# Transformer block: convolution mixer, feed-forward, sparse and cross attention, expert layer

A Trainium2 kernel in raw Bass, and a series of changes to it. Each change is traced through the code, then its result is given.

Weights stream by DMA into the eight slots of `ring`; each load is queued with the chunk it replaces in its slot. `ahead` splits each weight unit of up to 1024 columns into a high part in `HI` and a remainder in `LO`, three places in rotation, and `exact` multiplies the parts on TensorE in three matmuls. ScalarE and VectorE evacuate the PSUM banks that `take` hands out in rotation, and `bank_free`, `unit_free` and `op_free` keep the tokens that a later writer waits for. Each `do` appends an instruction to one engine's queue with explicit semaphore waits and, unless `signal` is false, returns a token of semaphore and count. The conditioning vectors come from `ada`, which multiplies the conditioning column by streamed weights and adds a bias row by matmul.

## The inputs

The reference program's inputs, by name, type and shape:

~~~text
x: float32 [1, 256, 1024]
c: float32 [1, 1024]
ada_w: float32 [1, 1024, 6144]
ada_b: float32 [1, 6144]
norm1_g: float32 [1, 1024]
w_in: float32 [1, 1024, 2048]
b_in: float32 [1, 2048]
a_ln_g: float32 [1, 512]
a_ln_b: float32 [1, 512]
a_spatial_w: float32 [1, 8, 128, 128]
a_spatial_b: float32 [1, 8, 128]
b_conv_w: float32 [1, 31, 512]
b_conv_b: float32 [1, 512]
b_gn_g: float32 [1, 512]
b_gn_b: float32 [1, 512]
out_norm_a_g: float32 [1, 512]
out_norm_b_g: float32 [1, 512]
w_out: float32 [1, 1024, 1024]
norm2_g: float32 [1, 1024]
w_ffn_in: float32 [1, 1024, 5632]
w_ffn_out: float32 [1, 2816, 1024]
ada_f_w: float32 [1024, 2048]
ada_f_b: float32 [2048]
norm_f_g: float32 [1024]
mem_2: float32 [1, 256, 1024]
mix_norm_2: float32 [1, 1024]
w_in_2: float32 [1, 1024, 2632]
pool_w_2: float32 [1, 4, 128, 128]
pool_scale_2: float32 [1, 512]
q_norm_2: float32 [1, 64]
k_norm_2: float32 [1, 64]
idx_k_norm_2: float32 [1, 64]
w_out_2: float32 [1, 1024, 1024]
xattn_norm_2: float32 [1, 1024]
mem_norm_2: float32 [1, 1024]
xattn_wq_2: float32 [1, 1024, 512]
xattn_wkv_2: float32 [1, 1024, 1024]
xattn_q_norm_2: float32 [1, 128]
xattn_k_norm_2: float32 [1, 128]
xattn_wo_2: float32 [1, 512, 1024]
ffn_norm_2: float32 [1, 1024]
router_group_w_2: float32 [1, 1024, 4]
router_group_b_2: float32 [1, 4]
router_expert_w_2: float32 [1, 1024, 32]
router_expert_b_2: float32 [1, 32]
expert_w_gate_2: float32 [1, 4, 8, 1024, 256]
expert_w_up_2: float32 [1, 4, 8, 1024, 256]
expert_w_down_2: float32 [1, 4, 8, 256, 1024]
~~~

## The kernel

This version passes the check below. Parts that the changes do not touch are left out, as marked.

~~~python
from contextlib import ExitStack
import numpy as np
import concourse.bass as bass
from concourse import mybir
F32 = mybir.dt.float32
F32R = mybir.dt.float32r
ALU = mybir.AluOpType
ACT = mybir.ActivationFunctionType
AX = mybir.AxisListType
P = 128
NT = 2
D = 1024
EPS = 1e-6
TAPS = 31
DFF = 2816
NZ = 2632
SLOTS = 8
UNITS = 3
CAP = 64
NEXP = 32
FILL = -1.0e38
TAKEN = -3.0e38
class Engine:
    def __init__(self, sem):
        self.sem, self.count, self.items = sem, 0, []
    def do(self, fn, *args, after=(), signal=True, **kw):
        if signal:
            self.count += 1
        if len(args) == 1 and isinstance(args[0], ByRound):
            args = args[0].args
        self.items.append((fn, args, kw, flat(after), signal))
        return (self.sem, self.count) if signal else None
    def dma(self, fn, dst, src, sem, after=()):
        self.items.append((fn, (dst, src), {}, flat(after), sem))
    def last(self):
        return (self.sem, self.count)
# ... lines 37 to 62 left out
def flat(tokens):
    if tokens is None:
        return []
    if isinstance(tokens, tuple) and len(tokens) == 2 and isinstance(tokens[1], int):
        return [tokens]
    return [t for part in tokens for t in flat(part)]
class ByRound:
    def __init__(self, args):
        self.args = args
class Chunk:
    def __init__(self, view, token):
        self.view, self.ready, self.free = view, token, None
def bc(ap, axis, shape):
    return ap.unsqueeze(axis).to_broadcast(shape)
class Unit:
    def __init__(self, chunk, view, last):
        self.chunk, self.view, self.last = chunk, view, last
        self.hi = self.lo = self.ready = None
def build(nc, A, out):
    ctx = ExitStack()
    with ctx:
        def sb(name, shape, dt=F32, where=ctx):
            return where.enter_context(nc.sbuf_tensor(name, shape, dt))
        def sem(name):
            return ctx.enter_context(nc.semaphore(name))
        ring = sb("ring", [P, SLOTS, 2048])
        X = sb("X", [P, NT, D])
        XN = sb("XN", [P, NT, D])
        ident = sb("ident", [P, P])
        ones = sb("ones", [P, P])
        Z = sb("Z", [P, NT, NZ])
        SR = sb("SR", [P, 2, 8, 256])
        QT = sb("QT", [P, 4, 256])
        KT = sb("KT", [P, 4, 256])
        PT = sb("PT", [P, 8, 2, P])
        YT = sb("YT", [P, 8, 256])
        KM = sb("KM", [P, 4, 256])
        VM = sb("VM", [P, NT, 512])
# ... lines 101 to 109 left out
        AH = sb("AH", [P, 8, 256], F32R, first)
        AL = sb("AL", [P, 8, 256], F32R, first)
        HI = sb("HI", [P, UNITS, 1024], F32R, first)
        LO = sb("LO", [P, UNITS, 1024], F32R, first)
        ah = sb("ATH", [P, 2, 256], F32R, first)
        al = sb("ATL", [P, 2, 256], F32R, first)
        CN = sb("CN", [P, 3, 512], F32, first)
        JK = sb("JK", [P, 512], F32, first)
        KI = XN[:, 1, 0:256]
# ... lines 119 to 129 left out
        ps = [ctx.enter_context(nc.psum_tensor(f"ps{i}", [P, 512], F32)) for i in range(8)]
# ... lines 131 to 138 left out
        turn = [0]
        def take(banks=range(8)):
            banks = list(banks)
            turn[0] += 1
            return banks[turn[0] % len(banks)]
        def load(*parts):
            s = slot_turn[0] % len(slots)
            slot_turn[0] += 1
            dmas = [(dst(slots[s]), src) for dst, src in parts]
            slot_count[s] += 16 * len(dmas)
            c = Chunk(slots[s], (slot_sem[s], slot_count[s]))
            stream.append((slot_last[s], dmas, s))
            slot_last[s] = c
            return c
        def kn(k, n):
            return lambda s: s[:, 0:k * n].rearrange("p (k n) -> p k n", k=k)
        def rows8(w, c0, n, k0, nk):
            return (kn(nk, n), w.rearrange("(p k) n -> p k n", p=P)[:, k0:k0 + nk, c0:c0 + n])
        def rows128(w, c0, n, k0, nk):
            return (kn(nk, n), w.rearrange("(k p) n -> p k n", p=P)[:, k0:k0 + nk, c0:c0 + n])
        def half(w, n, kh, rows=rows8):
            return load(rows(w, 512 * n, 512, 4 * kh, 4))
        small = []
        def const(dst, src, s):
            small.append((dst, src, s))
        def vop(fn, *args, after=(), chain=True, **kw):
            own = v.last() if chain and v.count else None
            return v.do(fn, *args, after=[own, after], **kw)
        def aop(fn, *args, after=(), chain=True, **kw):
            own = a.last() if chain and a.count else None
            return a.do(fn, *args, after=[own, after], **kw)
        def gop(fn, *args, after=(), chain=True, **kw):
            own = g.last() if chain and g.count else None
            return g.do(fn, *args, after=[own, after], **kw)
# ... lines 173 to 214 left out
        def rstd(dst, src, n, after):
            vop(ts, dst, src, 1.0 / n, EPS, ALU.mult, ALU.add, after=after)
            t = aop(act, dst, dst, ACT.Sqrt, after=v.last(), chain=False)
            return vop(nc.vector.reciprocal, dst, dst, after=t)
        ss_free = [None]
        def squares(t, n, after):
            return aop(act, JK[:, :], X[:, t, 512 * n:512 * n + 512], ACT.Square,
                       accum_out=ss[:, t, n:n + 1], after=[after, ss_free[0]])
        def row_scale():
            vop(tt, rs[:, :], ss[:, :, 0], ss[:, :, 1], ALU.add, after=a.last())
            ss_free[0] = v.last()
            return rstd(rs[:, :], rs[:, :], D, None)
        def scaled(ready):
            out_ = []
            for t in range(NT):
                if t:
                    out_.append(aop(act, XN[:, t, :], X[:, t, :], ACT.Copy, scale=rs[:, t:t + 1],
                                    after=[ready], chain=False))
                else:
                    out_.append(vop(ts, XN[:, t, :], X[:, t, :], rs[:, t:t + 1], None, ALU.mult, after=ready,
                                    chain=False))
            return out_
        def turn_in(src, ready, cols=lambda k: slice(k, D, 8), kks=range(4), banks=range(8)):
            jobs = []
            for kk in kks:
                b = take(banks)
                for k in (2 * kk, 2 * kk + 1):
                    for t in range(NT):
                        last = k % 2 == 1 and t == 1
                        tok = pe.do(tr, ps[b][:, (k % 2) * 256 + t * P:(k % 2) * 256 + (t + 1) * P],
                                    src(t)[:, cols(k)], ident[:, :], signal=last,
                                    after=[ready[t] if isinstance(ready, list) else ready, t_id, bank_free[b]])
                jobs.append((kk, b, tok))
            return jobs
        cols128 = lambda k: slice(P * k, P * k + P)
        def turn_out(jobs, dst, scale, shift, after, engine="both"):
            done = {}
            for kk, b, tok in jobs:
                these = []
                for k in (2 * kk, 2 * kk + 1):
                    src = ps[b][:, (k % 2) * 256:(k % 2) * 256 + 256]
                    on_act = engine == "act" or (engine == "both" and kk % 2)
                    w = [tok, after]
                    if on_act:
                        if shift is None:
                            these.append(aop(act, dst[:, k, :], src, ACT.Copy, scale=scale[:, k:k + 1],
                                             after=w, chain=False))
                        else:
                            these.append(aop(act, dst[:, k, :], src, ACT.Identity, scale=scale[:, k:k + 1],
                                             bias=shift[:, k:k + 1], after=w, chain=False))
                    elif shift is None:
                        these.append(vop(ts, dst[:, k, :], src, scale[:, k:k + 1], None, ALU.mult,
                                         after=w, chain=False))
                    else:
                        these.append(vop(ts, dst[:, k, :], src, scale[:, k:k + 1], shift[:, k:k + 1],
                                         ALU.mult, ALU.add, after=w, chain=False))
                bank_free[b] = these
                done[kk] = these
            return done
        op_free = [None]
        def split(src, done, kks=range(4)):
            ready = {}
            for kk in kks:
                ks = slice(2 * kk, 2 * kk + 2)
                t1 = aop(act, AH[:, ks, :], src[:, ks, :], ACT.Copy, after=[done[kk], op_free[0]], chain=False)
                t2 = vop(tt, AL[:, ks, :], src[:, ks, :], AH[:, ks, :].bitcast(F32), ALU.subtract,
                         after=[t1, op_free[0]], chain=False)
                ready[2 * kk] = ready[2 * kk + 1] = [t1, t2]
            return ready
        units = []
        n_split, n_used = [0], [0]
        unit_free = [None] * UNITS
        def cut(chunk, n):
            out_ = []
            for i in range(0, n, 1024):
                w = min(1024, n - i)
                out_.append(Unit(chunk, chunk.view[:, i:i + w], i + w >= n))
            units.extend(out_)
            return out_
        def ahead(unit, m=UNITS - 1):
            if unit is not None:
                n_used[0] = units.index(unit) + 1
            upto = n_used[0] - 1 + m
            while n_split[0] <= min(upto, len(units) - 1):
                u = units[n_split[0]]
                i = n_split[0] % UNITS
                w = u.view.shape[1]
                u.index = i
                u.hi, u.lo = HI[:, i, 0:w], LO[:, i, 0:w]
                t1 = aop(act, u.hi, u.view, ACT.Copy, after=[u.chunk.ready, unit_free[i]], chain=False)
                u.ready = vop(tt, u.lo, u.view, u.hi.bitcast(F32), ALU.subtract, after=[t1, unit_free[i]],
                              chain=False)
                if u.last:
                    u.chunk.free = u.ready
                n_split[0] += 1
        def exact(dst, lh, ll, rh, rl, start, stop, after, signal=False):
            pe.do(mm, dst, lh, rh, start=start, stop=False, signal=False, after=after)
            pe.do(mm, dst, lh, rl, start=False, stop=False, signal=False)
            return pe.do(mm, dst, ll, rh, start=False, stop=stop, signal=signal)
        def declare(w, ns, rows, nk=8, k0=0):
            out_ = []
            for n in ns:
                us = []
                for kh in range(nk // 4):
                    c = load(rows(w, 512 * n, 512, k0 + 4 * kh, 4))
                    us += cut(c, 2048)
                out_.append((n, us))
            return out_
        def project(strips, ready, evac, bias=None, background=None, k0=0, banks=range(8)):
            for n, us in strips:
                bb = [take(banks), take(banks)]
                if bias is not None:
                    for t in range(NT):
                        pe.do(mm, ps[bb[t]][:, :], ones[0:1, :], bias.view[0:1, 512 * n:512 * n + 512], start=True,
                              stop=False, signal=False, after=[bias.ready, t_one, bank_free[bb[t]]])
                for i, u in enumerate(us):
                    ahead(u)
                    for t in range(NT):
                        for j in range(2):
                            k = 2 * i + j
                            last = i == len(us) - 1 and j == 1
                            x = slice(512 * j, 512 * j + 512)
                            tok = exact(ps[bb[t]][:, :], AH[:, k0 + k, P * t:P * t + P], AL[:, k0 + k, P * t:P * t + P],
                                        u.hi[:, x], u.lo[:, x], k == 0 and bias is None, last,
                                        [ready[k0 + k], u.ready, bank_free[bb[t]]], signal=last or (t == 1 and j == 1))
                        if i == len(us) - 1:
                            evac_tok = tok
                            if t == 0:
                                first_tok = tok
                    unit_free[u.index] = tok
                    if background is not None:
                        next(background, None)
                for t in range(NT):
                    bank_free[bb[t]] = evac(n, t, bb[t], (first_tok, evac_tok)[t])
            op_free[0] = tok
            return tok
# ... lines 351 to 354 left out
        MX = cm.view[:, 0:2048].rearrange("p (t d) -> p t d", t=2)
        HM = PT[:, :, :, :].rearrange("p a b c -> p (a b c)").rearrange("p (k n) -> p k n", k=8)
# ... lines 357 to 369 left out
        rstd(mst[:, 4:6], mst[:, 4:6], D, None)
        t_mx = [aop(act, MX[:, 0, :], MX[:, 0, :], ACT.Copy, scale=mst[:, 4:5], after=v.last(), chain=False),
                vop(ts, MX[:, 1, :], MX[:, 1, :], mst[:, 5:6], None, ALU.mult)]
        jobs = turn_in(lambda t: MX[:, t, :], t_mx)
        cm.free = jobs[-1][2]
        t_mT = split(HM, turn_out(jobs, HM, gcol[:, 4, :], None, c1))
        KS = Z[:, :, 0:512]
        ahead(None, 3)
        def kv_out(n, t, b, tok):
            if n == 0:
                for h in range(4):
                    aop(act, JK[:, P * h:P * h + P], ps[b][:, P * h:P * h + P], ACT.Square,
                        accum_out=mst[:, 8 + 4 * t + h:9 + 4 * t + h], after=[tok], chain=(h == 0))
                return aop(act, KS[:, t, :], ps[b][:, :], ACT.Copy, after=tok, chain=False)
            return aop(act, VM[:, t, :], ps[b][:, :], ACT.Copy, after=tok, chain=False)
        jobs = turn_in(lambda t: XN[:, t, :], t_xn)
        XT = SR[:, 0, :, :]
        t_xt = []
        for kk, b, tok in jobs:
            t1 = vop(copy, XT[:, 2 * kk:2 * kk + 2, :], ps[b][:, :].rearrange("p (k n) -> p k n", k=2), after=tok,
                     chain=False)
            bank_free[b] = t1
            t_xt.append(t1)
        t_xnfree = jobs[-1][2]
        project(kv_strips[0:1], t_mT, kv_out)
# ... lines 395 to 401 left out
        def heads_turned(src, ready, dst, scale):
            for hh in range(2):
                b = take()
                for h in (2 * hh, 2 * hh + 1):
                    for t in range(NT):
                        tok = pe.do(tr, ps[b][:, (h % 2) * 256 + t * P:(h % 2) * 256 + t * P + P],
                                    src[:, t, P * h:P * h + P], ident[:, :], signal=(h % 2 == 1 and t == 1),
                                    after=[ready, bank_free[b]])
                bank_free[b] = aop(act, dst[:, 2 * hh:2 * hh + 2, :], ps[b][:, :].rearrange("p (h n) -> p h n", h=2),
                                   ACT.Copy, scale=scale, after=[tok, c3], chain=False)
            return a.last(), tok
        t_km, t_kst = heads_turned(KS, t_ks, KM, xqk[:, 1:2])
        t_sil = aop(act, ccol[:, :], ccol[:, :], ACT.Silu, after=c1)
        t_cr = vop(copy, cr[:, :, :], bc(ccol[:, :], 2, [P, 8, 32]), after=t_sil)
        def ada_load(w, bias, q):
            row = load((lambda s: s[0:1, 0:2048], bias[:, 2048 * q:2048 * q + 2048]))
            return row, [[half(w, 4 * q + j, kh) for j in range(4)] for kh in range(2)]
        def ada(loaded, dst, dst_free):
            b = take()
            row, css = loaded
            for j in range(4):
                row.free = pe.do(mm, ps[b][32 * j:32 * j + 32, :], ones[0:1, 0:32], row.view[0:1, 512 * j:512 * j + 512],
                                 start=True, stop=False, after=[row.ready, t_one, bank_free[b]])
            for kh in range(2):
                cs = css[kh]
                for k in range(4):
                    for j in range(4):
                        last = kh == 1 and k == 3
                        tok = pe.do(mm, ps[b][32 * j:32 * j + 32, :], cr[:, 4 * kh + k, :],
                                    cs[j].view[:, k * 512:(k + 1) * 512], start=False, stop=last,
                                    signal=(k == 3), after=[t_cr, cs[j].ready])
                        if k == 3:
                            cs[j].free = tok
            t = aop(act, CN[:, dst, :], ps[b][:, :], ACT.Copy, after=[tok, dst_free], chain=False)
            bank_free[b] = t
            return t
        def columns(q, j0, ready, dst, free=None):
            b = take()
            for h in range(2):
                r = 32 * (j0 + h)
                for k in range(8):
                    tok = pe.do(mm, ps[b][64 * h:64 * h + 64, k:k + 1], CN[r:r + 1, q, k:512:8],
                                ones[r:r + 1, 0:1], start=True, stop=True, signal=(k == 7),
                                after=[ready, bank_free[b]])
            t = aop(act, colv[:, dst, :], ps[b][:, 0:8], ACT.Copy, after=[tok, free], chain=False)
            bank_free[b] = t
            return t
        def spread(q, j0, ready, n):
            b = take()
            r = 32 * (j0 + n)
            tok = pe.do(mm, ps[b][:, :], ones[r:r + 1, :], CN[r:r + 1, q, :], start=True, stop=True,
                        after=[ready, bank_free[b]])
            return b, tok
        def modscale(dst, sc, gi, after):
            return vop(stt, colv[:, dst, :], colv[:, sc, :], 1.0, gcol[:, gi, :], ALU.add, ALU.mult, after=after)
# ... lines 457 to 468 left out
        BC = XN[:, :, :].rearrange("p t (a n) -> p (t a) n", n=512)
# ... lines 470 to 474 left out
        U = Zf[:, 0:1024].rearrange("p (t n) -> p t n", t=2)
        V = Zf[:, 1024:2048].rearrange("p (t n) -> p t n", t=2)
        Y = Zf[:, 2048:4096].rearrange("p (t n) -> p t n", t=2)
        TM = Zf[:, 4096:5120].rearrange("p (t n) -> p t n", t=2)
        YC = flat2(SR[:, 0, :, :])[:, 0:4 * 286].rearrange("p (c n) -> p c n", c=4)
        CV = flat2(SR[:, 1, :, :])[:, 0:1024].rearrange("p (c n) -> p c n", c=4)
        SG = flat2(SR[:, 1, :, :])[:, 1024:2048].rearrange("p (c n) -> p c n", c=4)
# ... lines 482 to 492 left out
        WT = flat2(KT[:, :, :]).rearrange("p (h s) -> p h s", h=8)
        t_wT = []
        for hh in range(2):
            b = take()
            for h in range(4):
                tok = pe.do(tr, ps[b][:, h * P:(h + 1) * P], wsv[:, 4 * hh + h, :], ident[:, :],
                            signal=(h == 3), after=[t_ws, bank_free[b]])
            t = aop(act, WT[:, 4 * hh:4 * hh + 4, :], ps[b][:, :].rearrange("p (h s) -> p h s", h=4), ACT.Copy,
                    after=tok, chain=False)
            bank_free[b] = t
            t_wT.append(t)
        t_u = {}
        def in_out(n, t, b, tok):
            t_u[n, t] = aop(act, (U, V)[n][:, t, :], ps[b][:, :], ACT.Gelu, after=[tok, t_kst], chain=False)
            return t_u[n, t]
        bb = [take() for _ in range(4)]
        for i, (n, us) in enumerate(in_strips[2:4]):
            pass
        project([in_strips[0], in_strips[1]], t_op, in_out, bias=brow)
        brow.free = op_free[0]
        for dst, src, s in bcs:
            a.dma(nc.scalar.dma_start, dst, src, s, after=t_xnfree)
        t_y = []
        bb = [take() for _ in range(4)]
        toks = {}
        for i, (n, us) in enumerate(in_strips[2:4]):
            for q, u in enumerate(us):
                ahead(u)
                for ct in range(4):
                    for j in range(2):
                        k = 2 * q + j
                        x = slice(512 * j + P * ct, 512 * j + P * ct + P)
                        tok = exact(ps[bb[ct]][:, 256 * i:256 * i + 256], u.hi[:, x], u.lo[:, x], AH[:, k, :],
                                    AL[:, k, :], k == 0, k == 7, [t_op[k], u.ready, bank_free[bb[ct]]],
                                    signal=(j == 1))
                    toks[i, ct] = tok
# ... lines 529 to 538 left out
        prev = [None] * 4
        def taps(lo, hi):
            for j in range(lo, hi):
                for ct in range(4):
# ... lines 543 to 611 left out
        for t in range(NT):
            vop(tt, Y[:, t, 512:1024], Y[:, t, 512:1024], BC[:, 3, :], ALU.add, chain=(t == 0))
            aop(act, Y[:, t, 512:1024], Y[:, t, 512:1024], ACT.Silu, after=v.last(), chain=False)
        t_bcfree = v.last()
        for t in range(NT):
            aop(act, JK[:, :], Y[:, t, 512:1024], ACT.Square, accum_out=st2[:, 2 + t:3 + t])
        rstd(st2[:, 4:8], st2[:, 0:4], 512, a.last())
        for t in range(NT):
            for i in range(2):
                vop(ts, Y[:, t, 512 * i:512 * i + 512], Y[:, t, 512 * i:512 * i + 512],
                    st2[:, 4 + 2 * i + t:5 + 2 * i + t], None, ALU.mult, chain=(t == 0 and i == 0))
        ahead(None, 3)
        jobs = turn_in(lambda t: Y[:, t, :], v.last())
        t_op = split(YT, turn_out(jobs, YT, gcol[:, 6, :], None, [c1, c2, t_ytfree]))
        GA = flat2(SR[:, 1, 0:4, :])
        GB = flat2(SR[:, 1, 4:8, :])
        def spread_into(dst, q, j0, ready, free):
            for n in range(2):
                b, tok = spread(q, j0, ready, n)
                d = dst[:, 512 * n:512 * n + 512]
                bank_free[b] = aop(act, d, ps[b][:, :], ACT.Copy, after=[tok, free], chain=False)
            return a.last()
        def gated(gate, ready):
            def out_(n, t, b, tok):
                xs = X[:, t, 512 * n:512 * n + 512]
                t1 = vop(tt, TM[:, t, :], ps[b][:, :], gate[:, 512 * n:512 * n + 512], ALU.mult, after=[tok, ready])
                vop(tt, xs, TM[:, t, :], xs, ALU.add)
                squares(t, n, v.last())
                return t1
            return out_
        def added(stats=True):
            def out_(n, t, b, tok):
                xs = X[:, t, 512 * n:512 * n + 512]
                t1 = vop(tt, xs, ps[b][:, :], xs, ALU.add, after=tok)
                if stats:
                    squares(t, n, t1)
                return t1
            return out_
        t_ga = spread_into(GA, 1, 0, t_q1, [prev, t_cvfree])
        t_gb = spread_into(GB, 2, 2, t_q2, [t_y])
        project(out_strips, t_op, gated(GA, [t_ga]))
        w_fi = A["w_ffn_in"].rearrange("o k n -> (o k) n")
        w_fo = A["w_ffn_out"].rearrange("o k n -> (o k) n")
        def ffn_units(i):
            cg = load(rows8(w_fi, 256 * i, 256, 0, 8))
            cu = load(rows8(w_fi, DFF + 256 * i, 256, 0, 8))
            co = load((kn(2, D), w_fo[256 * i:256 * i + 256, :].rearrange("(j p) n -> p j n", p=P)))
            gu = cut(cg, 2048) + cut(cu, 2048)
            return gu, co
        t_m2 = modscale(4, 3, 1, [t_sc2])
        t_r = row_scale()
        t_xn = scaled([t_r, t_bcfree, g.last()])
        pend_units = ffn_units(0)
        ahead(None, 3)
        jobs = turn_in(lambda t: XN[:, t, :], t_xn)
        t_op = split(YT, turn_out(jobs, YT, colv[:, 4, :], colv[:, 2, :], [t_m2, t_sh2]))
        ATf = SR[:, 0, 0:2, :]
        SGf = SR[:, 0, 2:4, :]
        at_free = [None] * 2
        NF = DFF // P
        def ffn_out(f, u, ready):
            for t in range(NT):
                for n in range(2):
                    b = 4 + 2 * t + n
                    tok = exact(ps[b][:, :], ah[:, f % 2, P * t:P * t + P], al[:, f % 2, P * t:P * t + P],
                                u.hi[:, 512 * n:512 * n + 512], u.lo[:, 512 * n:512 * n + 512], f == 0, f == NF - 1,
                                [ready, u.ready, bank_free[b] if f == 0 else None], signal=(n == 1))
            at_free[f % 2] = tok
            unit_free[u.index] = tok
            return tok
        pend = []
        for i in range(DFF // 256):
            gu, co = pend_units
            mine, pend = pend, []
            bb = [take(range(4)), take(range(4))]
            for h in range(2):
                for q in range(2):
                    u = gu[2 * h + q]
                    ahead(u, 1)
                    for j in range(2):
                        b = bb[j]
                        for kk in range(4):
                            k = 4 * q + kk
                            x = slice(256 * kk + P * j, 256 * kk + P * j + P)
                            tok = exact(ps[b][:, 256 * h:256 * h + 256], u.hi[:, x], u.lo[:, x], AH[:, k, :],
                                        AL[:, k, :], k == 0, k == 7, [t_op[k], u.ready, bank_free[b]],
                                        signal=(kk == 3))
                        if h == 1 and q == 1:
                            f = 2 * i + j
                            t1 = aop(act, SGf[:, j, :], ps[b][:, 0:256], ACT.Silu, after=[tok, v.last()], chain=False)
                            t2 = vop(tt, ATf[:, j, :], SGf[:, j, :], ps[b][:, 256:512], ALU.mult,
                                     after=[t1], chain=False)
                            bank_free[b] = t2
                            t3 = aop(act, ah[:, j, :], ATf[:, j, :], ACT.Copy, after=[t2, at_free[j]], chain=False)
                            t4 = vop(tt, al[:, j, :], ATf[:, j, :], ah[:, j, :].bitcast(F32), ALU.subtract,
                                     after=[t3, at_free[j]], chain=False)
                            pend.append((f, t4))
                    unit_free[u.index] = tok
                    if h == 0 and q == 1 and mine:
                        pass
            ou = cut(co, 2048)
            if i + 1 < DFF // 256:
                pend_units = ffn_units(i + 1)
            ahead(ou[0], 1)
            for j in range(2):
                ahead(ou[j], 1)
                f, t4 = pend[j]
                tok = ffn_out(f, ou[j], t4)
        op_free[0] = tok
        for n in range(2):
            for t in range(NT):
                b = 4 + 2 * t + n
                bank_free[b] = gated(GB, [t_gb])(n, t, b, tok)
        nfg = load((lambda s: s[:, 0:D], A["norm_f_g"].rearrange("(o d) -> o d", o=1).to_broadcast([P, D])))
        w2 = A["w_in_2"].rearrange("o k n -> (o k) n")
        s_qi = declare(w2, [4], rows128)
        ckw = load(rows128(w2, 2560, NZ - 2560, 0, 8))
        u_kw = cut(ckw, 8 * (NZ - 2560))
        s_q = declare(w2, [1], rows128)
        for n in range(2):
            b, tok = spread(0, 2, t_q3, n)
            bank_free[b] = vop(stt, GA[:, 512 * n:512 * n + 512], ps[b][:, :], 1.0,
                               nfg.view[:, 512 * n:512 * n + 512], ALU.add, ALU.mult, after=[tok, nfg.ready],
                               chain=(n == 0))
        nfg.free = v.last()
        t_gb = spread_into(GB, 0, 0, t_q3, v.last())
        row_scale()
        for t in range(NT):
            vop(stt, X[:, t, :], X[:, t, :], rs[:, t:t + 1], GA, ALU.mult, ALU.mult, chain=(t == 0))
        for t in range(NT):
            vop(tt, X[:, t, :], X[:, t, :], GB, ALU.add, after=t_gb, chain=(t == 0))
            for n in range(2):
                squares(t, n, v.last())
        t_x = v.last()
        ahead(None, 3)
        jobs = turn_in(lambda t: X[:, t, :], t_x, cols=cols128)
        t_op = split(YT, turn_out(jobs, YT, gcol[:, 2, :], None, c3))
        t_rs = row_scale()
        t_z = {}
        zl = v.last()
        def z_out(n, t, b, tok):
            t_z[n, t] = aop(act, Z[:, t, 512 * n:512 * n + 512], ps[b][:, :], ACT.Copy, scale=rs[:, t:t + 1],
                            after=[tok, t_rs, zl], chain=False)
            return t_z[n, t]
        cg = mst_tables = None
        RT = CN[:, :, :].rearrange("p a n -> p (a n)")
        CG = RT[:, 0:384].rearrange("p (i t d) -> p i t d", i=3, t=2)
        SN = RT[:, 384:768].rearrange("p (i t d) -> p i t d", i=3, t=2)
        for i in range(3):
            hb = bc(hn[:, i, :], 1, [P, NT, 64])
            gop(nc.gpsimd.tensor_tensor, CG[:, i], rope[:, 0, :, :], hb, ALU.mult,
                after=[c3, a.last(), v.last(), pe.last()])
            for lo, hi in ((0, 32), (32, 0)):
                gop(nc.gpsimd.tensor_tensor, SN[:, i, :, lo:lo + 32], rope[:, 1, :, lo:lo + 32],
                    bc(hn[:, i, hi:hi + 32], 1, [P, NT, 32]), ALU.mult)
        t_tab = g.last()
        SC = SR[:, 0, :, :]
        RS = SR[:, 1, :, :]
# ... lines 770 to 800 left out
        def chainof(*gens):
            for x in gens:
                yield from x
        def mark(name, box):
            box[name] = v.last()
            yield
# ... lines 807 to 846 left out
        QI = YT[:, 4:8, :]
# ... lines 848 to 856 left out
        SX = XN[:, 0, :].rearrange("p (a t n) -> p a t n", a=2, t=2)
# ... lines 858 to 868 left out
        for t in range(NT):
            W = P * (t + 1)
            R_ = (R0, R1)[t]
# ... lines 872 to 878 left out
        def index_scores():
            last = [None, None]
            for h in range(8):
                for t in range(NT):
                    W = P * (t + 1)
                    R_ = (R0, R1)[t]
# ... lines 885 to 893 left out
            for t in range(NT):
                W = P * (t + 1)
                last[t] = vop(nc.vector.memset, SX[0:64, 0, t, W - 64:W], FILL, after=last[t], chain=False)
            for r in range(8):
                for t in range(NT):
                    W = P * (t + 1)
                    last[t] = vop(nc.vector.max, st[:, 48 + 8 * t:56 + 8 * t], SX[:, 0, t, 0:W], after=last[t],
                                  chain=False)
                for t in range(NT):
                    W = P * (t + 1)
# ... lines 904 to 907 left out
            for t in range(NT):
                W = P * (t + 1)
# ... lines 910 to 920 left out
        MT = SR[:, 1, 4:8, :]
# ... lines 922 to 954 left out
        O = XN[:, 1, :].rearrange("p (t n) -> p t n", t=2)
        BK = [0, 1, 2, 3, 4, 5]
        def softmax_start(t, nh, W, ready):
            SC_, o = SCs[t], 32 * t
            vop(red, st[:, o:o + nh], SC_[:, 0:nh, 0:W], AX.X, ALU.max, after=ready)
            vop(ts, st[:, o + 8:o + 8 + nh], st[:, o:o + nh], -1.0, None, ALU.mult)
            for h in range(nh):
                t_e = aop(act, SC_[:, h, 0:W], SC_[:, h, 0:W], ACT.Exp, bias=st[:, o + 8 + h:o + 9 + h],
                          accum_out=st[:, o + 16 + h:o + 17 + h], after=v.last(), chain=False)
            return t_e
        def softmax_end(t, nh, t_e, nk, values, vready, dst, ob, PT_, free):
            SC_, o = SCs[t], 32 * t
            vop(nc.vector.reciprocal, st[:, o + 24:o + 24 + nh], st[:, o + 16:o + 16 + nh], after=t_e)
            per = 4 // nk
            t_p = []
            for h0 in range(0, nh, per):
                b = take(BK)
                for i in range(per):
                    for kt in range(nk):
                        last = i == per - 1 and kt == nk - 1
                        tok = pe.do(tr, ps[b][:, P * (i * nk + kt):P * (i * nk + kt) + P],
                                    SC_[:, h0 + i, P * kt:P * kt + P], ident[:, :], signal=last,
                                    after=[t_e, bank_free[b]])
                src = ps[b][:, :].rearrange("p (i k n) -> p i k n", i=per, k=nk)
                w = [tok, free]
                if (h0 // per) % 2:
                    t1 = vop(copy, PT_[:, h0:h0 + per, 0:nk, :], src, after=w, chain=False)
                else:
                    t1 = aop(act, PT_[:, h0:h0 + per, 0:nk, :], src, ACT.Copy, after=w, chain=False)
                bank_free[b] = t1
                t_p += [t1] * per
            dv = 512 // nh
            for h in range(nh):
                for kt in range(nk):
                    tok = pe.do(mm, ps[ob][:, dv * h:dv * h + dv], PT_[:, h, kt, :], values(kt, h), start=(kt == 0),
                                stop=(kt == nk - 1), signal=(h == nh - 1 and kt == nk - 1),
                                after=[t_p[h], vready, bank_free[ob]])
            t1 = vop(tt, dst.rearrange("p (h d) -> p h d", h=nh),
                     ps[ob][:, :].rearrange("p (h d) -> p h d", h=nh), bc(st[:, o + 24:o + 24 + nh], 2, [P, nh, dv]),
                     ALU.mult, after=[tok])
            bank_free[ob] = t1
            return t1, tok
# ... lines 997 to 1007 left out
        for t in range(NT):
            W = P * (t + 1)
            for quad in range(2):
                bb, tok = pair_scores(t, W, QT, lambda par, h, w: KT[64 * par:64 * par + 64, h // 2, 0:w],
                                      [t_qT, t_kT], quad, BK)
                for par in range(2):
                    src = ps[bb[par]][:, :].rearrange("p (i n) -> p i n", i=2)[:, :, 0:W]
                    dst = SCs[t][:, 4 * quad + par:4 * quad + par + 3:2, 0:W]
                    bank_free[bb[par]] = vop(stt, dst, src, 0.125, bc(SX[:, 1, t, 0:W], 1, [P, 2, W]),
                                             ALU.mult, ALU.add, after=[tok, t_sel, tok2, box["k"]],
                                             chain=(quad == 0 and par == 0))
            t_e.append(softmax_start(t, 8, W, v.last()))
        ahead(None, 3)
        t_o = []
        for t in range(NT):
            t1, tok = softmax_end(t, 8, t_e[t], t + 1, lambda kt, h: Z[:, kt, 1536 + 64 * h:1600 + 64 * h],
                                  [t_z[3, 0], t_z[3, 1]], O[:, t, :], 6 + t, PTs[t], [t_sel, t_tab])
            t_o.append(t1)
        t_pv = tok
        t1, t_otr = turn_rows(4, t_o)
        t_op = split(YT, {2: t1, 3: t1}, kks=(2, 3))
        project(s_attn, t_op, added(), k0=4)
        s_wq = declare(A["xattn_wq_2"].rearrange("o k n -> (o k) n"), [0], rows128)
        s_wo = declare(A["xattn_wo_2"].rearrange("o k n -> (o k) n"), [0, 1], rows128, nk=4)
        t_x = v.last()
        ahead(None, 3)
        jobs = turn_in(lambda t: X[:, t, :], t_x, cols=cols128)
        t_op = split(YT, turn_out(jobs, YT, gcol[:, 3, :], None, c3))
        t_rs = row_scale()
        QS = Z[:, :, 0:512]
        def q_out(n, t, b, tok):
            t1 = aop(act, QS[:, t, :], ps[b][:, :], ACT.Copy, scale=rs[:, t:t + 1], after=[tok, t_rs], chain=False)
            for h in range(4):
                aop(act, JK[:, P * h:P * h + P], QS[:, t, P * h:P * h + P], ACT.Square,
                    accum_out=st2[:, 4 * t + h:4 * t + h + 1], after=[t1], chain=(h == 0))
            return t1
        project(s_wq, t_op, q_out)
        rstd(st2[:, 0:8], st2[:, 0:8], P, a.last())
        for t in range(NT):
# ... lines 1047 to 1050 left out
        for t in range(NT):
            for hh in range(2):
                b = take(BK)
                for i in range(2):
                    h = 2 * hh + i
                    tok = pe.do(mm, ps[b][:, 256 * i:256 * i + 256], QT[:, h, P * t:P * t + P], KM[:, h, :],
                                start=True, stop=True, signal=(i == 1), after=[t_qk, t_km, bank_free[b]])
                bank_free[b] = vop(ts, SCs[t][:, 2 * hh:2 * hh + 2, :], ps[b][:, :].rearrange("p (h n) -> p h n", h=2),
                                   float(P ** -0.5), None, ALU.mult, after=[tok, t_pv], chain=(hh == 0))
            t_e.append(softmax_start(t, 4, 256, v.last()))
        ahead(None, 3)
        t_o = []
        for t in range(NT):
            t1, tok = softmax_end(t, 4, t_e[t], 2, lambda kt, h: VM[:, kt, P * h:P * h + P], t_vm,
                                  O[:, t, :], 6 + t, PTx[t], [t_pv, t_otr])
            t_o.append(t1)
        t1, t_otr = turn_rows(0, t_o)
        t_op = split(YT, {0: t1, 1: t1}, kks=(0, 1))
        project(s_wo, t_op, added())
        t_first = [pe.last(), v.last(), a.last(), g.last()]
        first.close()
        more_slots = ctx.enter_context(nc.sbuf_tensor("ring2", [P, 6, 2048], F32))
        for i in range(6):
            slots.append(more_slots[:, i, :])
            slot_last[SLOTS + i] = Chunk(None, None)
            slot_last[SLOTS + i].free = t_first
        slot_turn[0] = slot_turn[0] % SLOTS
        t_xw = v.last()
        HT = YT
# ... lines 1080 to 1084 left out
        R = PT[:, :, :, :].rearrange("p a b c -> p (a b c)")
# ... lines 1086 to 1096 left out
        L = small_tile(2, 36)
# ... lines 1098 to 1121 left out
        def first_max(x, n, mx, tmp, onehot):
            vop(red, mx, x, AX.X, ALU.max)
            vop(tt, tmp, x, bc(mx, 2, [P, 2, n]), ALU.is_equal)
            vop(tt, tmp, tmp, bc(desc[:, 0:n], 1, [P, 2, n]), ALU.mult)
            vop(red, s2, tmp, AX.X, ALU.max)
            vop(tt, onehot, tmp, bc(s2, 2, [P, 2, n]), ALU.is_equal)
        LG, LE = L[:, :, 0:4], L[:, :, 4:36]
# ... lines 1129 to 1166 left out
        XG = [Zf[:, 0:4096].rearrange("p (k n) -> p k n", k=8)]
        D8 = QT[:, :, :].rearrange("p a b -> p (a b)").rearrange("p (t n) -> p t n", t=2)
        G8 = KT[:, :, :].rearrange("p a b -> p (a b)").rearrange("p (t n) -> p t n", t=2)
        DT = [KM, VM[:, :, :].rearrange("p t n -> p (t n)").rearrange("p (q n) -> p q n", q=4)]
        HID = [YT[:, i, :] for i in range(2)]
        SIL = [YT[:, 2 + i, :] for i in range(2)]
        HDT = [YT[:, 4 + i, :] for i in range(2)]
        YS = [SR[:, 1, 4 * i:4 * i + 4, :].rearrange("p a b -> p (a b)") for i in range(2)]
# ... lines 1175 to 1191 left out
        B_H, B_Y, B_M = [0], [1, 2], [3]
# ... lines 1193 to 1283 left out
        W = {}
# ... lines 1285 to 1324 left out
        def lvop(fn, *args, after=(), **kw):
            return lv.do(fn, *args, after=[lv.last() if lv.count else None, after], **kw)
# ... lines 1327 to 1378 left out
        def more(eng):
            eng.wait_ge(*t_most)
            return eng.value_load(most[0:1, 0:1], min_val=0, max_val=256)
# ... lines 1382 to 1404 left out
        def _(pool):
            g.emit(pool)
            with pool.If(more(pool) > CAP):
                pool.wait_ge(s_go, 1)
                for sm in (lp.sem, lv.sem, la.sem, s_w):
                    pool.sem_inc(sm, 1)
        @block.scalar
        def _(eng):
            for dst, src, s in small:
                eng.dma_start(dst, src, allow_slow_non_contiguous=True).then_inc(s, 16)
            a.emit(eng)
            with eng.If(more(eng) > CAP):
                with eng.Fori(0, NEXP) as i:
                    la.emit_round(eng, i, per_round)
        @block.vector
        def _(dve):
            v.emit(dve)
            with dve.If(more(dve) > CAP):
                with dve.Fori(0, NEXP) as i:
                    lv.emit_round(dve, i, per_round)
        @block.tensor
        def _(te):
            pe.emit(te)
            with te.If(more(te) > CAP):
                with te.Fori(0, NEXP) as i:
                    lp.emit_round(te, i, per_round)
_INS = ['x', 'c', 'ada_w', 'ada_b', 'norm1_g', 'w_in', 'b_in', 'a_ln_g', 'a_ln_b', 'a_spatial_w', 'a_spatial_b',
# ... lines 1432 to 1448 left out
def kernel(**inputs):
# ... lines 1450 to 1456 left out
    for name in _INS + sorted(tables):
        arr = _np.ascontiguousarray(inputs[name] if name in inputs else tables[name])
        arrays[f"in_{name}_dram"] = arr
        args[name] = nc.dram_tensor(f"in_{name}_dram", arr.shape, _mybir.dt.from_np(arr.dtype),
# ... lines 1461 to 1464 left out
    out = nc.dram_tensor("out_0_dram", (1, 256, 1024), _mybir.dt.from_np(_np.dtype("float32")),
# ... lines 1466 to 1470 left out
~~~

## The check

Each version is built for the chip and then run in the instruction-level simulator with its race detector on. The run must end, and the outputs must be finite and agree with the reference within bounds. A version can fail by a data race (a PSUM bank conflict among them), a semaphore race, a deadlock, NaN or inf, wrong values, a read of memory that it has not written, or a refusal by the build. The simulator fills memory that was never written with NaN and refuses most reads of bytes that still belong to an earlier tile.

## Change 1, to the kernel above

~~~diff
--- before.py
+++ after.py
@@ -743,7 +743,7 @@
             for n in range(2):
                 squares(t, n, v.last())
         t_x = v.last()
-        ahead(None, 3)
+        ahead(None, 2)
         jobs = turn_in(lambda t: X[:, t, :], t_x, cols=cols128)
         t_op = split(YT, turn_out(jobs, YT, gcol[:, 2, :], None, c3))
         t_rs = row_scale()
@@ -1017,7 +1017,7 @@
                                              ALU.mult, ALU.add, after=[tok, t_sel, tok2, box["k"]],
                                              chain=(quad == 0 and par == 0))
             t_e.append(softmax_start(t, 8, W, v.last()))
-        ahead(None, 3)
+        ahead(None, 2)
         t_o = []
         for t in range(NT):
             t1, tok = softmax_end(t, 8, t_e[t], t + 1, lambda kt, h: Z[:, kt, 1536 + 64 * h:1600 + 64 * h],
~~~

This change lowers the count passed to `ahead(None, ...)` from 3 to 2 before the transposes of `X` for the `w_in_2` projections and before the first pair of `softmax_end` calls. Two things are to be checked: whether every unit has its `u.ready` set by a later `ahead` before a matmul names it, and whether the later splits wait on nothing queued behind them.

The FFN loop ends with `ahead(ou[j], 1)`, which leaves `n_used[0]` at n, one past the last unit used. `upto = n_used[0] - 1 + m` with m = 2 then splits n and n + 1, the first two of the four units of `s_qi`. `project` opens every unit with `ahead(u)`; for unit n that gives `upto` n + 2, the three units that a count of 3 names. Before `project(s_attn, t_op, added(), k0=4)` the sum is identical, and `ahead(u)` stands in front of the `exact` that reads `u.hi`. Each `u.ready` is set before use.

The postponed split of n + 2 writes the place of n - 1, since `UNITS` is 3. `unit_free[u.index] = tok` was stored when the matmuls of n - 1 were queued, in front of those of n. For `s_qi`, unit n + 2 opens the second chunk; eight loads back lies the gate chunk of FFN pair 9, freed by a split already queued. `softmax_end` names no unit and no chunk, so nothing there waits for a split that now stands behind it.

Verdict: it passes the check.

Result: the version passed the check.

## Change 2, on top of change 1

~~~diff
--- before.py
+++ after.py
@@ -292,9 +292,7 @@
             units.extend(out_)
             return out_
         def ahead(unit, m=UNITS - 1):
-            if unit is not None:
-                n_used[0] = units.index(unit) + 1
-            upto = n_used[0] - 1 + m
+            upto = units.index(unit) + m if unit is not None else n_split[0] + m - 1
             while n_split[0] <= min(upto, len(units) - 1):
                 u = units[n_split[0]]
                 i = n_split[0] % UNITS
@@ -374,7 +372,7 @@
         cm.free = jobs[-1][2]
         t_mT = split(HM, turn_out(jobs, HM, gcol[:, 4, :], None, c1))
         KS = Z[:, :, 0:512]
-        ahead(None, 3)
+        ahead(None, 2)
         def kv_out(n, t, b, tok):
             if n == 0:
                 for h in range(4):
@@ -743,7 +741,7 @@
             for n in range(2):
                 squares(t, n, v.last())
         t_x = v.last()
-        ahead(None, 2)
+        ahead(None, 3)
         jobs = turn_in(lambda t: X[:, t, :], t_x, cols=cols128)
         t_op = split(YT, turn_out(jobs, YT, gcol[:, 2, :], None, c3))
         t_rs = row_scale()
@@ -1017,7 +1015,7 @@
                                              ALU.mult, ALU.add, after=[tok, t_sel, tok2, box["k"]],
                                              chain=(quad == 0 and par == 0))
             t_e.append(softmax_start(t, 8, W, v.last()))
-        ahead(None, 2)
+        ahead(None, 3)
         t_o = []
         for t in range(NT):
             t1, tok = softmax_end(t, 8, t_e[t], t + 1, lambda kt, h: Z[:, kt, 1536 + 64 * h:1600 + 64 * h],
~~~

This change makes `ahead(None, m)` count `m` units from `n_split` rather than from the last unit used, and adjusts three of the counts passed to it. Two things are to be checked: whether each `units` entry already occupying its place in `HI` and `LO` has its matmuls recorded in `unit_free` before that place is split again, and whether each unit is split before `project` reads it.

`i = n_split[0] % UNITS` gives three places. Number the four units of `s_wq` 0 to 3; `s_wo`, with `nk=4`, has one chunk of two units for each of two strips, 4 to 7. In `project(s_wq, t_op, q_out)` the call for unit 3 has `upto` 5, so 4 and 5 are split and the count stands at 6.

The `ahead(None, 3)` after `softmax_start(t, 4, 256, v.last())` now has `upto` 6 + 3 - 1 = 8 and splits both 6 and 7. Unit 6 takes the place of unit 3, whose matmuls are recorded. Unit 7 takes the place of unit 4, which no matmul has read. `unit_free` there still holds the token of unit 1, so nothing stops the overwrite.

As for the second place, `ahead(u)` always reaches `u` itself, so every unit is split before `project` reads it. The `u.ready` of unit 4 only marks its first filling, though. Strip 0 of `s_wo` multiplies k = 0 and 1 by the weights of strip 1, k = 2 and 3, and columns 0 to 511 of `X` receive wrong sums.

Verdict: it gives wrong values.

Result: the version gave wrong values.

~~~text
output 0 (1, 256, 1024): relative error 8.113e-01 (under 2e-2 is asked for); farthest at (0, 253, 416): -18.62942123413086 for 43.73363494873047
~~~

## Change 3, on top of change 1

~~~diff
--- before.py
+++ after.py
@@ -282,7 +282,7 @@
                 ready[2 * kk] = ready[2 * kk + 1] = [t1, t2]
             return ready
         units = []
-        n_split, n_used = [0], [0]
+        n_split = [0]
         unit_free = [None] * UNITS
         def cut(chunk, n):
             out_ = []
@@ -292,9 +292,7 @@
             units.extend(out_)
             return out_
         def ahead(unit, m=UNITS - 1):
-            if unit is not None:
-                n_used[0] = units.index(unit) + 1
-            upto = n_used[0] - 1 + m
+            upto = units.index(unit) + m if unit is not None else n_split[0] + m - 1
             while n_split[0] <= min(upto, len(units) - 1):
                 u = units[n_split[0]]
                 i = n_split[0] % UNITS
@@ -374,7 +372,7 @@
         cm.free = jobs[-1][2]
         t_mT = split(HM, turn_out(jobs, HM, gcol[:, 4, :], None, c1))
         KS = Z[:, :, 0:512]
-        ahead(None, 3)
+        ahead(None, 2)
         def kv_out(n, t, b, tok):
             if n == 0:
                 for h in range(4):
@@ -420,8 +418,8 @@
             b = take()
             row, css = loaded
             for j in range(4):
-                row.free = pe.do(mm, ps[b][32 * j:32 * j + 32, :], ones[0:1, 0:32], row.view[0:1, 512 * j:512 * j + 512],
-                                 start=True, stop=False, after=[row.ready, t_one, bank_free[b]])
+                pe.do(mm, ps[b][32 * j:32 * j + 32, :], ones[0:1, 0:32], row.view[0:1, 512 * j:512 * j + 512],
+                      start=True, stop=False, signal=False, after=[row.ready, t_one, bank_free[b]])
             for kh in range(2):
                 cs = css[kh]
                 for k in range(4):
@@ -432,6 +430,7 @@
                                     signal=(k == 3), after=[t_cr, cs[j].ready])
                         if k == 3:
                             cs[j].free = tok
+            row.free = tok
             t = aop(act, CN[:, dst, :], ps[b][:, :], ACT.Copy, after=[tok, dst_free], chain=False)
             bank_free[b] = t
             return t
@@ -620,7 +619,7 @@
             for i in range(2):
                 vop(ts, Y[:, t, 512 * i:512 * i + 512], Y[:, t, 512 * i:512 * i + 512],
                     st2[:, 4 + 2 * i + t:5 + 2 * i + t], None, ALU.mult, chain=(t == 0 and i == 0))
-        ahead(None, 3)
+        ahead(None, 2)
         jobs = turn_in(lambda t: Y[:, t, :], v.last())
         t_op = split(YT, turn_out(jobs, YT, gcol[:, 6, :], None, [c1, c2, t_ytfree]))
         GA = flat2(SR[:, 1, 0:4, :])
@@ -1030,7 +1029,7 @@
         s_wq = declare(A["xattn_wq_2"].rearrange("o k n -> (o k) n"), [0], rows128)
         s_wo = declare(A["xattn_wo_2"].rearrange("o k n -> (o k) n"), [0, 1], rows128, nk=4)
         t_x = v.last()
-        ahead(None, 3)
+        ahead(None, 2)
         jobs = turn_in(lambda t: X[:, t, :], t_x, cols=cols128)
         t_op = split(YT, turn_out(jobs, YT, gcol[:, 3, :], None, c3))
         t_rs = row_scale()
@@ -1058,7 +1057,7 @@
                 bank_free[b] = vop(ts, SCs[t][:, 2 * hh:2 * hh + 2, :], ps[b][:, :].rearrange("p (h n) -> p h n", h=2),
                                    float(P ** -0.5), None, ALU.mult, after=[tok, t_pv], chain=(hh == 0))
             t_e.append(softmax_start(t, 4, 256, v.last()))
-        ahead(None, 3)
+        ahead(None, 2)
         t_o = []
         for t in range(NT):
             t1, tok = softmax_end(t, 4, t_e[t], 2, lambda kt, h: VM[:, kt, P * h:P * h + P], t_vm,
~~~

This change counts `ahead(None, m)` from `n_split`, lowers several counts to 2, and makes `ada`'s bias matmuls unsignalled, with `row.free` set to the last weight matmul. Two things are to be checked: whether every chunk in `css` can be loaded before `row.free` is signalled, and whether no `HI`/`LO` place is split again before its previous unit's matmuls have set `unit_free`.

One `ada_load` makes nine loads, `row` and then eight halves, and `slots` has eight entries while `ada` runs. The last half, `css[1][3]`, reuses the slot of `row`, and `load` queues it with `slot_last[s]`, so it starts only after `row.free`. The bias matmuls now return no token, and `row.free` is `tok` of kh = 1, k = 3, j = 3. On PE's queue, where MATMULs start in program order, kh = 1, k = 0, j = 3 stands twelve earlier and waits for `css[1][3]` to land. The load needs the final matmul, which needs the blocked one, which needs the load: a closed circle.

The second place is also broken. With `s_wq` as units 0 to 3 and `s_wo` as 4 to 7, `n_split[0]` is 6 after `project(s_wq, t_op, q_out)`. `ahead(None, 2)` splits 6 and 7, and 7 overwrites unit 4 before its matmuls. PE never gets that far: `ada` fills `CN`, which `spread_into(GA, 1, 0, t_q1, [prev, t_cvfree])` reads long before `project(s_wo, t_op, added())`. The deadlock is met first.

Verdict: it deadlocks.

Result: the version deadlocked.

~~~text
DeadlockException: Deadlock detected!
simulate(): machine quiescent with 52 timeline(s) still parked — deadlock:
  core 0 I-1759: parked on SemWait { wait: SyncWait { sync_type: semaphore, id: 102, ant_name: Some("s_act"), wait_mode: sem_ge_imm, wait_value: Some(47), wait_reg: None }, receive_overhead_ns: 7 }
  core 0 I-1761: parked on DeviceAcquire { device: Engine { engine: DVE, component: WAIT_STAGE }, role: OTHER, parts: DeviceParts { mask: 65535, mode: 0 } }
  core 0 I-1762: parked on DeviceAcquire { device: Engine { engine: DVE, component: WAIT_STAGE }, role: OTHER, parts: DeviceParts { mask: 65535, mode: 0 } }
  core 0 I-1763: parked on DeviceAcquire { device: Engine { engine: DVE, component: WAIT_STAGE }, role: OTHER, parts: DeviceParts { mask: 65535, mode: 0 } }
[cut]
~~~

## Change 4, to the kernel above

~~~diff
--- before.py
+++ after.py
@@ -253,7 +253,7 @@
                 these = []
                 for k in (2 * kk, 2 * kk + 1):
                     src = ps[b][:, (k % 2) * 256:(k % 2) * 256 + 256]
-                    on_act = engine == "act" or (engine == "both" and kk % 2)
+                    on_act = engine == "act" or (engine == "both" and k % 2)
                     w = [tok, after]
                     if on_act:
                         if shift is None:
~~~

This change makes `turn_out`, with engine "both", choose between ScalarE and VectorE by `k` instead of `kk`, so each bank's two halves are evacuated by different engines. Two things are to be checked: whether the `chain=False` reads of the two halves of one bank `ps[b]` are kept from colliding, and whether every consumer of `done[kk]` and `bank_free[b]` waits for both engines' tokens.

`turn_in` writes k = 2kk to columns 0 to 255 and k = 2kk + 1 to columns 256 to 511 of one `ps[b]`, 512 fp32 values or 2048 bytes, a single bank. In `turn_out` the even k now goes to `vop(ts, ...)` and the odd k to `aop(act, ...)`, each over all 128 partitions. Both carry `chain=False` and the same `w = [tok, after]`. In `turn_out(jobs, HM, gcol[:, 4, :], None, c1)` these are the transposes' token and `c1`; neither reader names the other's token, so VectorE and ScalarE may read the bank together.

The Trainium skill (PSUM — Partial Sum Buffer) counts two engines in one bank and quadrant as a collision, reads against reads and disjoint columns included; the hardware does not arbitrate, and the data can come back wrong.

The second place is sound. `these` collects both tokens, `bank_free[b]` and `done[kk]` both hold that list, and `flat` expands it into two waits. `split` waits for `done[kk]`, and the next `turn_in` for `bank_free[b]`. The unordered pair of reads is the fault.

Verdict: it fails with a data race.

Result: the version failed with a data race.

~~~text
PsumBankConflict: PSUM bank conflict (core 0): DVE READ(ps1) and the earlier Activation READ(ps1) both use PSUM bank 1, partitions 0-31, and nothing orders them: the earlier instruction is Activation instruction #40 and engine DVE is only synchronized with Activation instructions through #39. Two engines may not access one 2048-byte PSUM bank within the same 32-partition quadrant at the same time, reads included and whether or not their bytes overlap (here partitions 0-127 on Activation and 0-127 on DVE): the bank is one single-ported RAM per partition and the hardware does not arbitrate. On trn2 the NEFF runs to completion and NRT reports TRAINIUM_NC_ERROR_TYPE_PSUM_COLLISION (NRT_EXEC_COMPLETED_WITH_ERR, code 1004), a colliding read can return corrupted data and a colliding Activation or DVE write is mostly dropped; measured for every pairing of a PE write, an Activation read or write and a DVE read or write in one block, clean across quadrants and across banks. Order the two with a semaphore wait, or put them on different banks. (neuron-cc's scheduler fences such pairs, in a pass concourse does not run; Tile serializes the accesses to each PSUM bank.)
[cut]
~~~

## Change 5, to the kernel above

~~~diff
--- before.py
+++ after.py
@@ -432,6 +432,7 @@
                                     signal=(k == 3), after=[t_cr, cs[j].ready])
                         if k == 3:
                             cs[j].free = tok
+            row.free = tok
             t = aop(act, CN[:, dst, :], ps[b][:, :], ACT.Copy, after=[tok, dst_free], chain=False)
             bank_free[b] = t
             return t
@@ -656,12 +657,12 @@
             cg = load(rows8(w_fi, 256 * i, 256, 0, 8))
             cu = load(rows8(w_fi, DFF + 256 * i, 256, 0, 8))
             co = load((kn(2, D), w_fo[256 * i:256 * i + 256, :].rearrange("(j p) n -> p j n", p=P)))
-            gu = cut(cg, 2048) + cut(cu, 2048)
-            return gu, co
+            return cg, cu, co
         t_m2 = modscale(4, 3, 1, [t_sc2])
         t_r = row_scale()
         t_xn = scaled([t_r, t_bcfree, g.last()])
-        pend_units = ffn_units(0)
+        ffn_w = [ffn_units(0)]
+        ffn_gu = [cut(ffn_w[0][0], 2048) + cut(ffn_w[0][1], 2048)]
         ahead(None, 3)
         jobs = turn_in(lambda t: XN[:, t, :], t_xn)
         t_op = split(YT, turn_out(jobs, YT, colv[:, 4, :], colv[:, 2, :], [t_m2, t_sh2]))
@@ -679,44 +680,51 @@
             at_free[f % 2] = tok
             unit_free[u.index] = tok
             return tok
+        NPAIR = DFF // 256
         pend = []
-        for i in range(DFF // 256):
-            gu, co = pend_units
-            mine, pend = pend, []
-            bb = [take(range(4)), take(range(4))]
-            for h in range(2):
-                for q in range(2):
-                    u = gu[2 * h + q]
-                    ahead(u, 1)
+        for i in range(NPAIR + 1):
+            if i < NPAIR:
+                gu, co = ffn_gu[i], ffn_w[i][2]
+                if i + 1 < NPAIR:
+                    ffn_w.append(ffn_units(i + 1))
+                    nxt = cut(ffn_w[i + 1][0], 2048)
+                    outs_next = cut(co, 2048)
+                    ffn_gu.append(nxt + cut(ffn_w[i + 1][1], 2048))
+                else:
+                    outs_next = cut(co, 2048)
+                bb = [take(range(4)), take(range(4))]
+            for z in range(4):
+                if z == 2 and i > 0:
                     for j in range(2):
-                        b = bb[j]
-                        for kk in range(4):
-                            k = 4 * q + kk
-                            x = slice(256 * kk + P * j, 256 * kk + P * j + P)
-                            tok = exact(ps[b][:, 256 * h:256 * h + 256], u.hi[:, x], u.lo[:, x], AH[:, k, :],
-                                        AL[:, k, :], k == 0, k == 7, [t_op[k], u.ready, bank_free[b]],
-                                        signal=(kk == 3))
-                        if h == 1 and q == 1:
-                            f = 2 * i + j
-                            t1 = aop(act, SGf[:, j, :], ps[b][:, 0:256], ACT.Silu, after=[tok, v.last()], chain=False)
-                            t2 = vop(tt, ATf[:, j, :], SGf[:, j, :], ps[b][:, 256:512], ALU.mult,
-                                     after=[t1], chain=False)
-                            bank_free[b] = t2
-                            t3 = aop(act, ah[:, j, :], ATf[:, j, :], ACT.Copy, after=[t2, at_free[j]], chain=False)
-                            t4 = vop(tt, al[:, j, :], ATf[:, j, :], ah[:, j, :].bitcast(F32), ALU.subtract,
-                                     after=[t3, at_free[j]], chain=False)
-                            pend.append((f, t4))
-                    unit_free[u.index] = tok
-                    if h == 0 and q == 1 and mine:
-                        pass
-            ou = cut(co, 2048)
-            if i + 1 < DFF // 256:
-                pend_units = ffn_units(i + 1)
-            ahead(ou[0], 1)
-            for j in range(2):
-                ahead(ou[j], 1)
-                f, t4 = pend[j]
-                tok = ffn_out(f, ou[j], t4)
+                        ahead(outs[j])
+                        f, t4 = pend[j]
+                        tok = ffn_out(f, outs[j], t4)
+                    pend = []
+                if i == NPAIR:
+                    continue
+                h, q = divmod(z, 2)
+                u = gu[z]
+                ahead(u)
+                for j in range(2):
+                    b = bb[j]
+                    for kk in range(4):
+                        k = 4 * q + kk
+                        x = slice(256 * kk + P * j, 256 * kk + P * j + P)
+                        tok = exact(ps[b][:, 256 * h:256 * h + 256], u.hi[:, x], u.lo[:, x], AH[:, k, :],
+                                    AL[:, k, :], k == 0, k == 7, [t_op[k], u.ready, bank_free[b]],
+                                    signal=(kk == 3))
+                    if z == 3:
+                        f = 2 * i + j
+                        t1 = aop(act, SGf[:, j, :], ps[b][:, 0:256], ACT.Silu, after=[tok, v.last()], chain=False)
+                        t2 = vop(tt, ATf[:, j, :], SGf[:, j, :], ps[b][:, 256:512], ALU.mult,
+                                 after=[t1], chain=False)
+                        bank_free[b] = t2
+                        t3 = aop(act, ah[:, j, :], ATf[:, j, :], ACT.Copy, after=[t2, at_free[j]], chain=False)
+                        t4 = vop(tt, al[:, j, :], ATf[:, j, :], ah[:, j, :].bitcast(F32), ALU.subtract,
+                                 after=[t3, at_free[j]], chain=False)
+                        pend.append((f, t4))
+                unit_free[u.index] = tok
+            outs = outs_next
         op_free[0] = tok
         for n in range(2):
             for t in range(NT):
@@ -753,7 +761,6 @@
             t_z[n, t] = aop(act, Z[:, t, 512 * n:512 * n + 512], ps[b][:, :], ACT.Copy, scale=rs[:, t:t + 1],
                             after=[tok, t_rs, zl], chain=False)
             return t_z[n, t]
-        cg = mst_tables = None
         RT = CN[:, :, :].rearrange("p a n -> p (a n)")
         CG = RT[:, 0:384].rearrange("p (i t d) -> p i t d", i=3, t=2)
         SN = RT[:, 384:768].rearrange("p (i t d) -> p i t d", i=3, t=2)
~~~

This change sets `row.free` in `ada` to the last weight matmul and moves each FFN pair's `ffn_out` calls into the middle of the next pair, cutting units in a new order. Two things are to be checked: whether the cut order matches the use order, so that `unit_free` and `at_free` guard each overwrite, and whether `ada`'s last weight load can start before `row.free` is signalled.

The cuts give the gate and up units of pair 0, then per pass `cut(ffn_w[i + 1][0], 2048)`, `cut(co, 2048)` and `cut(ffn_w[i + 1][1], 2048)`, two units each; the pass of the last pair cuts only `co`. The loop uses `gu[0]`, `gu[1]`, at z = 2 the two `outs`, then `gu[2]`, `gu[3]`: the same order. `ahead(u)` for index x fills x + 2 in the place of x - 1, whose `unit_free` the loop or `ffn_out` has stored. `ffn_out` of the previous pair sets `at_free` at z = 2, and `t3` and `t4` wait for it at z = 3. These guards hold.

`ada_load` issues nine loads, `row` and eight halves, into eight slots. `css[1][3]` gets the slot of `row` and is queued with it through `slot_last[s]`. `row.free` ends as the token of kh = 1, k = 3, j = 3. The Trainium skill (TensorE: Matmul & The Clock Gate) keeps MATMULs in program order, and kh = 1, k = 0, j = 3, twelve places in front, waits for `css[1][3]`. That load waits for `row.free`, which waits behind the blocked matmul, so `ada` deadlocks.

Verdict: it deadlocks.

Result: the version deadlocked.

~~~text
DeadlockException: Deadlock detected!
simulate(): machine quiescent with 52 timeline(s) still parked — deadlock:
  core 0 I-1784: parked on SemWait { wait: SyncWait { sync_type: semaphore, id: 102, ant_name: Some("s_act"), wait_mode: sem_ge_imm, wait_value: Some(47), wait_reg: None }, receive_overhead_ns: 7 }
  core 0 I-1786: parked on DeviceAcquire { device: Engine { engine: DVE, component: WAIT_STAGE }, role: OTHER, parts: DeviceParts { mask: 65535, mode: 0 } }
  core 0 I-1787: parked on DeviceAcquire { device: Engine { engine: DVE, component: WAIT_STAGE }, role: OTHER, parts: DeviceParts { mask: 65535, mode: 0 } }
  core 0 I-1788: parked on DeviceAcquire { device: Engine { engine: DVE, component: WAIT_STAGE }, role: OTHER, parts: DeviceParts { mask: 65535, mode: 0 } }
[cut]
~~~

## Change 6, to the kernel above

~~~diff
--- before.py
+++ after.py
@@ -505,9 +505,6 @@
         def in_out(n, t, b, tok):
             t_u[n, t] = aop(act, (U, V)[n][:, t, :], ps[b][:, :], ACT.Gelu, after=[tok, t_kst], chain=False)
             return t_u[n, t]
-        bb = [take() for _ in range(4)]
-        for i, (n, us) in enumerate(in_strips[2:4]):
-            pass
         project([in_strips[0], in_strips[1]], t_op, in_out, bias=brow)
         brow.free = op_free[0]
         for dst, src, s in bcs:
~~~

This change deletes four `take()` calls whose banks were unused and an empty loop over `in_strips[2:4]`, so every later `take` starts from a turn count lower by four. Two things are to be checked: whether no later `take` returns a bank whose current user has yet to record its release in `bank_free`, and whether `bb`, `i`, `n` and `us` are assigned again before being read.

`take` returns `banks[turn[0] % len(banks)]`, so consecutive calls over one list of eight give eight distinct banks from any starting count. The deleted calls issued no instruction and wrote no `bank_free`. `project([in_strips[0], in_strips[1]], t_op, in_out, bias=brow)` takes two banks for a strip and stores both `evac` tokens before the next two. The remaining `bb = [take() for _ in range(4)]` gets the four banks after those. `turn_in` holds four of eight until `turn_out` writes `bank_free[b]`. In the FFN `take(range(4))` depends on the count modulo 4, which four fewer calls leave unchanged, and the output sums stay in `b = 4 + 2 * t + n`. `BK` leaves out banks 6 and 7, which `softmax_end` receives as `6 + t`. The list has six banks, so its sequence does shift, but the score loops and `softmax_end` store `bank_free` for the one or two banks they took before the next `take`. These users wait for `bank_free[b]` before writing.

`project` and `in_out` use their own `n`, `us`, `i` and `bb`. After them `bb` is assigned anew, and `for i, (n, us) in enumerate(in_strips[2:4]):` sets `i`, `n` and `us` before `toks[i, ct] = tok` and the inner loop read them. Nothing depends on the deleted values.

Verdict: it passes the check.

Result: the version passed the check.
